# Start-up buffers of the shared causal-convolution up-projection that reuse memory of later buffers: ordering and reservation for the FFN and GDN forms

A Trainium2 kernel in raw Bass, reviewed for correctness before it was run.

## The reference

~~~python
import math
import jax, jax.numpy as jnp
from jax import lax
import numpy as np
D_MODEL = 1024
BATCH = 1
SEQ = 1024
DEPTH = 2
DEC_BATCH = 8
DEC_SEQ = 8
PAST_LEN = 1024
PAGE_SIZE = 128
N_EVEN = (DEPTH + 1) // 2
N_ODD = DEPTH // 2
H_A = 8
DH_A = 64
FOX_W = H_A * DH_A
Q_BLOCK = 128
H_B = 8
DH_B = 64
RW_W = H_B * DH_B
R_W = 64
R_A = 64
R_V = 32
R_G = 128
RW_GN_EPS = 64e-5
H_C = 8
DK_C = 128
DV_C = 128
GDN_K = H_C * DK_C
GDN_V = H_C * DV_C
GDN_QKV = 2 * GDN_K + GDN_V
CONV_C = 4
GDN_CHUNK = 64
D_FF = 2816
CONV_F = 3
EPS = 1e-6
FOX_COLS = 4 * FOX_W + H_A
RW_COLS = 3 * RW_W + R_W + R_A + R_G
EV_IN = FOX_COLS + RW_COLS
EV_MIX = FOX_W + RW_W
OD_IN = GDN_QKV + GDN_V + 2 * H_C
kernel_name = 'fox_rwkv7_gdn_convffn_hybrid_step'
F32 = jnp.float32
def rmsnorm(x, g, eps=EPS):
    xf = x.astype(F32)
    y = xf * lax.rsqrt(jnp.mean(xf * xf, axis=-1, keepdims=True) + eps)
    return (y * g.astype(F32)).astype(x.dtype)
def l2norm(x, eps=1e-6):
    xf = x.astype(F32)
    return xf * lax.rsqrt(jnp.sum(xf * xf, axis=-1, keepdims=True) + eps)
def split_cols(p, sizes):
    offs = [int(o) for o in np.cumsum(sizes)[:-1]]
    return jnp.split(p, offs, axis=-1)
def causal_dwconv(prev, x, w):
    width = w.shape[0]
    T = x.shape[1]
    xx = jnp.concatenate([prev.astype(x.dtype), x], axis=1)
    y = xx[:, 0:T] * w[0]
    for i in range(1, width):
        y = y + xx[:, i:i + T] * w[i]
    return y, xx[:, T:]
def fox_attend_prompt(q, k, v, logf):
    B, T, H, Dh = q.shape
    n_blk = T // Q_BLOCK
    scale = Dh ** -0.5
    Fk = jnp.cumsum(logf, axis=1).transpose(0, 2, 1)
    qb = q.reshape(B, n_blk, Q_BLOCK, H, Dh).transpose(1, 0, 2, 3, 4)
    Fqb = Fk.reshape(B, H, n_blk, Q_BLOCK).transpose(2, 0, 1, 3)
    kpos = jnp.arange(T)
    def one_block(args):
        qi, Fq, blk = args
        s = jnp.einsum('bqhd,bkhd->bhqk', qi, k, preferred_element_type=F32) * scale
        s = s + Fq[..., :, None] - Fk[..., None, :]
        qpos = blk * Q_BLOCK + jnp.arange(Q_BLOCK)
        s = jnp.where(kpos[None, :] <= qpos[:, None], s, -jnp.inf)
        p = jax.nn.softmax(s, axis=-1)
        return jnp.einsum('bhqk,bkhd->bqhd', p.astype(v.dtype), v)
    o = lax.map(one_block, (qb, Fqb, jnp.arange(n_blk)))
    return o.transpose(1, 0, 2, 3, 4).reshape(B, T, H, Dh)
def fox_attend_sample(q, k, v, logf, pool_k, pool_v, pool_lf, page_table):
    B, T, H, Dh = q.shape
    k_past = pool_k[page_table].reshape(B, -1, H, Dh)
    v_past = pool_v[page_table].reshape(B, -1, H, Dh)
    lf_past = pool_lf[page_table].reshape(B, -1, H)
    P = k_past.shape[1]
    k_all = jnp.concatenate([k_past.astype(k.dtype), k], axis=1)
    v_all = jnp.concatenate([v_past.astype(v.dtype), v], axis=1)
    Fk = jnp.cumsum(jnp.concatenate([lf_past.astype(F32), logf], axis=1), axis=1).transpose(0, 2, 1)
    Fq = Fk[..., P:]
    s = jnp.einsum('bqhd,bkhd->bhqk', q, k_all, preferred_element_type=F32) * (Dh ** -0.5)
    s = s + Fq[..., :, None] - Fk[..., None, :]
    mask = jnp.arange(P + T)[None, :] <= (P + jnp.arange(T))[:, None]
    p = jax.nn.softmax(jnp.where(mask, s, -jnp.inf), axis=-1)
    return jnp.einsum('bhqk,bkhd->bqhd', p.astype(v_all.dtype), v_all)
def rwkv7_scan(S0, r, w, k, v, a, b):
    def step(S, inp):
        rt, wt, kt, vt, at, bt = inp
        sa = jnp.einsum('bhij,bhj->bhi', S, at)
        S = S * wt[:, :, None, :] + sa[..., None] * bt[:, :, None, :] + vt[..., None] * kt[:, :, None, :]
        return S, jnp.einsum('bhij,bhj->bhi', S, rt)
    xs = tuple(t.transpose(1, 0, 2, 3) for t in (r, w, k, v, a, b))
    S, y = lax.scan(step, S0, xs)
    return y.transpose(1, 0, 2, 3), S
def rwkv7_mix(p, shift_prev, S0, v_first, e, W):
    B, T, _ = p.shape
    p_prev = jnp.concatenate([shift_prev[:, None, :].astype(p.dtype), p[:, :-1]], axis=1)
    ps = p + (p_prev - p) * W['rw_mu'][e]
    r, k, v, wd, ad, gd = split_cols(ps, [RW_W, RW_W, RW_W, R_W, R_A, R_G])
    w_log = -jax.nn.softplus(-(W['rw_w0'][e] + jnp.tanh(wd) @ W['rw_w2'][e]).astype(F32)) - 0.5
    decay = jnp.exp(-jnp.exp(w_log))
    a = jax.nn.sigmoid((W['rw_a0'][e] + ad @ W['rw_a2'][e]).astype(F32))
    g = jax.nn.sigmoid(gd) @ W['rw_g2'][e]
    if e == 0:
        v_first = v
    else:
        gate = jax.nn.sigmoid(W['rw_v0'][e - 1] + (v @ W['rw_v1'][e - 1]) @ W['rw_v2'][e - 1])
        v = v + (v_first - v) * gate
    hs = (B, T, H_B, DH_B)
    hw = (H_B, DH_B)
    rf = r.astype(F32).reshape(hs)
    kf = k.astype(F32).reshape(hs)
    vf = v.astype(F32).reshape(hs)
    af = a.reshape(hs)
    kk = l2norm(kf * W['rw_k_k'][e].reshape(hw))
    kf = kf * (1.0 + (af - 1.0) * W['rw_k_a'][e].reshape(hw))
    y, S = rwkv7_scan(S0.astype(F32), rf, decay.reshape(hs), kf, vf, -kk, kk * af)
    mu = jnp.mean(y, axis=-1, keepdims=True)
    var = jnp.mean(jnp.square(y - mu), axis=-1, keepdims=True)
    y = (y - mu) * lax.rsqrt(var + RW_GN_EPS)
    y = y * W['rw_ln_w'][e].reshape(hw) + W['rw_ln_b'][e].reshape(hw)
    y = y + jnp.sum(rf * kf * W['rw_r_k'][e], axis=-1, keepdims=True) * vf
    y = y.reshape(B, T, RW_W).astype(p.dtype) * g
    return y, p[:, -1], S, v_first
def gated_delta_chunked(q, k, v, g, beta, S0):
    B, T, H, Dk = q.shape
    Dv = v.shape[-1]
    C = math.gcd(T, GDN_CHUNK)
    N = T // C
    def chunks(t):
        return t.reshape(B, N, C, H, -1).transpose(1, 0, 3, 2, 4)
    qc, kc, vc = chunks(q), chunks(k), chunks(v)
    gc = g.reshape(B, N, C, H).transpose(1, 0, 3, 2)
    bc = beta.reshape(B, N, C, H).transpose(1, 0, 3, 2)
    G = jnp.cumsum(gc, axis=-1)
    tril = jnp.tril(jnp.ones((C, C), bool))
    strict = jnp.tril(jnp.ones((C, C), bool), -1)
    diff = G[..., :, None] - G[..., None, :]
    gamma = jnp.where(tril, jnp.exp(jnp.where(tril, diff, 0.0)), 0.0)
    kb = kc * bc[..., None]
    M = jnp.where(strict, jnp.einsum('nbhid,nbhjd->nbhij', kb, kc) * gamma, 0.0)
    eye = jnp.eye(C, dtype=F32)
    Tinv = lax.linalg.triangular_solve(eye + M, jnp.broadcast_to(eye, M.shape), left_side=True, lower=True)
    u = Tinv @ (vc * bc[..., None])
    wk = Tinv @ (kb * jnp.exp(G)[..., None])
    A = jnp.where(tril, jnp.einsum('nbhid,nbhjd->nbhij', qc, kc) * gamma, 0.0)
    def step(S, inp):
        qi, ki, ui, wi, Gi, Ai = inp
        v_new = ui - wi @ S
        o = (qi * jnp.exp(Gi)[..., None]) @ S + Ai @ v_new
        Gl = Gi[..., -1:]
        S = S * jnp.exp(Gl)[..., None] + jnp.einsum('bhcd,bhce->bhde', ki * jnp.exp(Gl - Gi)[..., None], v_new)
        return S, o
    S, o = lax.scan(step, S0, (qc, kc, u, wk, G, A))
    return o.transpose(1, 0, 3, 2, 4).reshape(B, T, H, Dv), S
def gdn_mix(p, conv_prev, S0, o_idx, W):
    B, T, _ = p.shape
    qkv, z, bl, al = split_cols(p, [GDN_QKV, GDN_V, H_C, H_C])
    qkv, new_conv = causal_dwconv(conv_prev, qkv, W['gdn_conv_w'][o_idx])
    qkv = jax.nn.silu(qkv)
    q, k, v = split_cols(qkv, [GDN_K, GDN_K, GDN_V])
    q = l2norm(q.reshape(B, T, H_C, DK_C)) * (DK_C ** -0.5)
    k = l2norm(k.reshape(B, T, H_C, DK_C))
    v = v.astype(F32).reshape(B, T, H_C, DV_C)
    beta = jax.nn.sigmoid(bl.astype(F32))
    g = -jnp.exp(W['gdn_A_log'][o_idx].astype(F32)) * jax.nn.softplus(al.astype(F32) + W['gdn_dt_bias'][o_idx])
    o, S = gated_delta_chunked(q, k, v, g, beta, S0.astype(F32))
    o = rmsnorm(o, W['gdn_norm_w'][o_idx]) * jax.nn.silu(z.astype(F32).reshape(B, T, H_C, DV_C))
    return o.reshape(B, T, GDN_V).astype(p.dtype), new_conv, S
def run_trunk(x, fox_past, rw_state, rw_shift, gdn_state, gdn_conv, ffn_conv, page_table, W):
    B, T, _ = x.shape
    fk, fv, flf, rwS, rwSh, gS, gCv, fCv = [], [], [], [], [], [], [], []
    v_first = None
    for layer in range(DEPTH):
        xn = rmsnorm(x, W['norm_mix'][layer])
        if layer % 2 == 0:
            e = layer // 2
            p = xn @ W['ev_w_in'][e]
            q, k, v, og, fl = split_cols(p[..., :FOX_COLS], [FOX_W, FOX_W, FOX_W, FOX_W, H_A])
            q = rmsnorm(q.reshape(B, T, H_A, DH_A), W['fox_q_gain'][e])
            k = rmsnorm(k.reshape(B, T, H_A, DH_A), W['fox_k_gain'][e])
            v = v.reshape(B, T, H_A, DH_A)
            logf = jax.nn.log_sigmoid(fl.astype(F32) + W['fox_b_f'][e])
            if fox_past is None:
                o = fox_attend_prompt(q, k, v, logf)
            else:
                o = fox_attend_sample(q, k, v, logf, fox_past[0][e], fox_past[1][e], fox_past[2][e], page_table)
            o_a = o.reshape(B, T, FOX_W) * jax.nn.sigmoid(og)
            o_b, sh, S, v_first = rwkv7_mix(p[..., FOX_COLS:], rw_shift[e], rw_state[e], v_first, e, W)
            mix = jnp.concatenate([o_a, o_b], axis=-1) @ W['ev_w_out'][e]
            fk.append(k)
            fv.append(v)
            flf.append(logf)
            rwS.append(S)
            rwSh.append(sh)
        else:
            o_idx = layer // 2
            p = xn @ W['od_w_in'][o_idx]
            o_c, cv, S = gdn_mix(p, gdn_conv[o_idx], gdn_state[o_idx], o_idx, W)
            mix = o_c @ W['od_w_out'][o_idx]
            gS.append(S)
            gCv.append(cv)
        x = x + mix
        xn = rmsnorm(x, W['norm_ffn'][layer])
        h = xn @ W['ffn_w_up'][layer]
        h, buf = causal_dwconv(ffn_conv[layer], h, W['ffn_conv_w'][layer])
        h = h + W['ffn_conv_b'][layer]
        u, gt = jnp.split(h, 2, axis=-1)
        x = x + (jax.nn.silu(gt) * u) @ W['ffn_w_down'][layer]
        fCv.append(buf)
    y = rmsnorm(x, W['norm_out'])
    return (y, jnp.stack(fk), jnp.stack(fv), jnp.stack(flf), jnp.stack(rwS), jnp.stack(rwSh),
            jnp.stack(gS), jnp.stack(gCv), jnp.stack(fCv))
def setup_inputs(seed: int = 0) -> dict:
    key = jax.random.key(seed)
    ks = iter(jax.random.split(key, 64))
    def nrm(shape, s=1.0):
        return s * jax.random.normal(next(ks), shape, F32)
    def uni(shape, lo, hi):
        return jax.random.uniform(next(ks), shape, F32, lo, hi)
    n_pages = PAST_LEN // PAGE_SIZE
    n_used = DEC_BATCH * n_pages
    n_pool = n_used + n_used // 4
    page_table = jax.random.permutation(next(ks), n_pool)[:n_used].reshape(DEC_BATCH, n_pages).astype(jnp.int32)
    dt = jnp.exp(uni((N_ODD, H_C), math.log(1e-3), math.log(1e-1)))
    d = D_MODEL
    return {
        'x_prompt': nrm((BATCH, SEQ, d)),
        'x_sample': nrm((DEC_BATCH, DEC_SEQ, d)),
        'cache_fox_k': nrm((N_EVEN, n_pool, PAGE_SIZE, H_A, DH_A)),
        'cache_fox_v': nrm((N_EVEN, n_pool, PAGE_SIZE, H_A, DH_A)),
        'cache_fox_logf': jax.nn.log_sigmoid(4.0 + nrm((N_EVEN, n_pool, PAGE_SIZE, H_A))),
        'state_rwkv': nrm((N_EVEN, DEC_BATCH, H_B, DH_B, DH_B), 0.5),
        'state_rwkv_shift': nrm((N_EVEN, DEC_BATCH, RW_COLS)),
        'state_gdn': nrm((N_ODD, DEC_BATCH, H_C, DK_C, DV_C), 0.1),
        'state_gdn_conv': nrm((N_ODD, DEC_BATCH, CONV_C - 1, GDN_QKV)),
        'state_ffn_conv': nrm((DEPTH, DEC_BATCH, CONV_F - 1, 2 * D_FF)),
        'page_table': page_table,
        'norm_mix': 1.0 + nrm((DEPTH, d), 0.05),
        'norm_ffn': 1.0 + nrm((DEPTH, d), 0.05),
        'norm_out': 1.0 + nrm((d,), 0.05),
        'ev_w_in': nrm((N_EVEN, d, EV_IN), d ** -0.5),
        'ev_w_out': nrm((N_EVEN, EV_MIX, d), EV_MIX ** -0.5),
        'fox_b_f': uni((N_EVEN, H_A), 2.0, 6.0),
        'fox_q_gain': 1.0 + nrm((N_EVEN, DH_A), 0.05),
        'fox_k_gain': 1.0 + nrm((N_EVEN, DH_A), 0.05),
        'rw_mu': uni((N_EVEN, RW_COLS), 0.0, 1.0),
        'rw_w0': uni((N_EVEN, RW_W), -6.0, -1.0),
        'rw_w2': nrm((N_EVEN, R_W, RW_W), 0.1 * R_W ** -0.5),
        'rw_a0': nrm((N_EVEN, RW_W), 0.1),
        'rw_a2': nrm((N_EVEN, R_A, RW_W), R_A ** -0.5),
        'rw_g2': nrm((N_EVEN, R_G, RW_W), R_G ** -0.5),
        'rw_k_k': 0.85 + nrm((N_EVEN, RW_W), 0.05),
        'rw_k_a': 1.0 + nrm((N_EVEN, RW_W), 0.05),
        'rw_r_k': nrm((N_EVEN, H_B, DH_B), 0.1),
        'rw_ln_w': 1.0 + nrm((N_EVEN, RW_W), 0.05),
        'rw_ln_b': nrm((N_EVEN, RW_W), 0.01),
        'rw_v0': 0.5 + nrm((N_EVEN - 1, RW_W), 0.1),
        'rw_v1': nrm((N_EVEN - 1, RW_W, R_V), RW_W ** -0.5),
        'rw_v2': nrm((N_EVEN - 1, R_V, RW_W), 0.1 * R_V ** -0.5),
        'od_w_in': nrm((N_ODD, d, OD_IN), d ** -0.5),
        'od_w_out': nrm((N_ODD, GDN_V, d), GDN_V ** -0.5),
        'gdn_conv_w': nrm((N_ODD, CONV_C, GDN_QKV), CONV_C ** -0.5),
        'gdn_A_log': jnp.log(uni((N_ODD, H_C), 1.0, 16.0)),
        'gdn_dt_bias': dt + jnp.log(-jnp.expm1(-dt)),
        'gdn_norm_w': 1.0 + nrm((N_ODD, DV_C), 0.05),
        'ffn_w_up': nrm((DEPTH, d, 2 * D_FF), d ** -0.5),
        'ffn_conv_w': nrm((DEPTH, CONV_F, 2 * D_FF), CONV_F ** -0.5),
        'ffn_conv_b': nrm((DEPTH, 2 * D_FF), 0.02),
        'ffn_w_down': nrm((DEPTH, D_FF, d), D_FF ** -0.5),
    }
def reference(x_prompt, x_sample, cache_fox_k, cache_fox_v, cache_fox_logf, state_rwkv, state_rwkv_shift,
              state_gdn, state_gdn_conv, state_ffn_conv, page_table, norm_mix, norm_ffn, norm_out,
              ev_w_in, ev_w_out, fox_b_f, fox_q_gain, fox_k_gain, rw_mu, rw_w0, rw_w2, rw_a0, rw_a2, rw_g2,
              rw_k_k, rw_k_a, rw_r_k, rw_ln_w, rw_ln_b, rw_v0, rw_v1, rw_v2, od_w_in, od_w_out, gdn_conv_w,
              gdn_A_log, gdn_dt_bias, gdn_norm_w, ffn_w_up, ffn_conv_w, ffn_conv_b, ffn_w_down):
    W = dict(norm_mix=norm_mix, norm_ffn=norm_ffn, norm_out=norm_out, ev_w_in=ev_w_in, ev_w_out=ev_w_out,
             fox_b_f=fox_b_f, fox_q_gain=fox_q_gain, fox_k_gain=fox_k_gain, rw_mu=rw_mu, rw_w0=rw_w0,
             rw_w2=rw_w2, rw_a0=rw_a0, rw_a2=rw_a2, rw_g2=rw_g2, rw_k_k=rw_k_k, rw_k_a=rw_k_a, rw_r_k=rw_r_k,
             rw_ln_w=rw_ln_w, rw_ln_b=rw_ln_b, rw_v0=rw_v0, rw_v1=rw_v1, rw_v2=rw_v2, od_w_in=od_w_in,
             od_w_out=od_w_out, gdn_conv_w=gdn_conv_w, gdn_A_log=gdn_A_log, gdn_dt_bias=gdn_dt_bias,
             gdn_norm_w=gdn_norm_w, ffn_w_up=ffn_w_up, ffn_conv_w=ffn_conv_w, ffn_conv_b=ffn_conv_b,
             ffn_w_down=ffn_w_down)
    Bp = x_prompt.shape[0]
    dt = x_prompt.dtype
    (y_prompt, fk_p, fv_p, flf_p, rw_p, rwsh_p, gdn_p, gcv_p, fcv_p) = run_trunk(
        x_prompt, None,
        jnp.zeros((N_EVEN, Bp, H_B, DH_B, DH_B), F32),
        jnp.zeros((N_EVEN, Bp, RW_COLS), dt),
        jnp.zeros((N_ODD, Bp, H_C, DK_C, DV_C), F32),
        jnp.zeros((N_ODD, Bp, CONV_C - 1, GDN_QKV), dt),
        jnp.zeros((DEPTH, Bp, CONV_F - 1, 2 * D_FF), dt),
        page_table, W)
    (y_sample, fk_s, fv_s, flf_s, rw_s, rwsh_s, gdn_s, gcv_s, fcv_s) = run_trunk(
        x_sample, (cache_fox_k, cache_fox_v, cache_fox_logf), state_rwkv, state_rwkv_shift,
        state_gdn, state_gdn_conv, state_ffn_conv, page_table, W)
    return (y_prompt, y_sample, fk_p, fv_p, flf_p, fk_s, fv_s, flf_s, rw_p, rw_s, rwsh_p, rwsh_s,
            gdn_p, gdn_s, gcv_p, gcv_s, fcv_p, fcv_s)
_drawn_inputs = setup_inputs
def setup_inputs(seed=0):
    import zlib
    import numpy as np
    out = dict(_drawn_inputs(seed))
    spreads = {}
    factors = {'cache_fox_logf': 5.414, 'fox_q_gain': 8.0, 'rw_w2': 8.0, 'rw_ln_b': 8.0}
    for name, (base, spread) in spreads.items():
        noise = np.random.default_rng([zlib.crc32(name.encode()), seed]).standard_normal(out[name].shape)
        drawn = base * np.exp(spread * noise) if base else spread * noise
        out[name] = __import__('jax').numpy.asarray(drawn.astype(out[name].dtype))
    for name, factor in factors.items():
        out[name] = (out[name] * factor).astype(out[name].dtype)
    return out
~~~

## The kernel before

This version failed with a data race:

~~~text
RaceCondition: Single-core race (core 0)
WRITE(fup0_first_room) without proper synchronization with prior op READ(fup0_first_room) which is PE instruction #6857, but this WRITE is only synchronized with PE instructions through #6834.
Prior Instruction I-10251 :  PE Matmult out=[dt.float32@fup0_dn0_set+440:[[512, 128], [1, 20]]] in=[dt.float32@trunk_ident_set:[[128, 20], [1, 20]], dt.float32@fup0_first_room_set+2816:[[5632, 20], [1, 128]]] start_tensor_calc=True stop_tensor_calc=True is_transpose=True tile_size=(32, 128) tile_position=(0, 0) 
Current Instruction I-11527 : DVE TensorReduce wait:S[fup0_sq_p]>=1 out=[dt.float32@fup0_first_room_set+2912:[[5632, 128], [1, 364]]] in=[dt.float32@fup0_first_sq0_set:[[2912, 128], [1, 364], [364, 8]]] op=AluOpType.add axis=AxisListType.X  update:S[fup0_reduced]++1
~~~

Parts that the change does not touch are left out, as marked.

~~~python
import math
from contextlib import ExitStack
import concourse.bass as bass
from concourse import mybir
F32 = mybir.dt.float32
F32R = mybir.dt.float32r
I32 = mybir.dt.int32
ACT = mybir.ActivationFunctionType
ALU = mybir.AluOpType
AX = mybir.AxisListType
P = 128
D = 1024
KD = D // P
SEQ = 1024
NB, TS = 8, 8
NS = NB * TS
NTOK = SEQ + NS
NT = SEQ // P
GROUPS = [(0, 364), (364, 364), (728, 360)]
GW = 364
H, DH = 8, 64
FOX_W = H * DH
FOX_COLS = 4 * FOX_W + H
RW_W = H * DH
R_W, R_A, R_G = 64, 64, 128
RW_COLS = 3 * RW_W + R_W + R_A + R_G
EV_IN = FOX_COLS + RW_COLS
PAST, PAGE = 1024, 128
NPG = PAST // PAGE
N_POOL = NB * NPG + NB * NPG // 4
DK = 128
GDN_W = H * DK
GDN_QKV = 3 * GDN_W
OD_IN = GDN_QKV + GDN_W + 2 * H
D_FF = 2816
NF = D_FF // P
EPS = 1e-6
RW_GN_EPS = 64e-5
RW_DECAY = -0.6065306597126334
NEG = -1e30
class Phase:
# ... lines 42 to 51 left out
    def sb(self, name, shape, dt=F32):
        return self.ctx.enter_context(self.nc.sbuf_tensor(f"{self.name}_{name}", shape, dt))
    def ps(self, name, shape, dt=F32):
        return self.ctx.enter_context(self.nc.psum_tensor(f"{self.name}_{name}", shape, dt))
    def sem(self, name):
        self.sems.append(self.nc.alloc_semaphore(name=f"{self.name}_{name}"))
# ... lines 58 to 93 left out
def front(nc, C, x, gain, xT, xh, xl, w, cw, n, dst, prw, keep):
    with Phase(nc, "p") as ph:
        N, NX, NBUF, NACC = NT + 1, 3, 2, 3
        loops, ragged = divmod(n - 2, 2)
        PIECES = KD // 2
# ... lines 99 to 359 left out
def store_y(nc, C, xT, gain, y):
    with Phase(nc, "sty") as ph:
# ... lines 362 to 370 left out
        N = NT + 1
# ... lines 372 to 421 left out
def project_rows(nc, name, xh, xl, rstd, w, cw, n, dst):
    with Phase(nc, name) as ph:
        loops, ragged = divmod(n, 2)
        NBUF, NACC = 2, 3
# ... lines 426 to 435 left out
        N = NT + 1
# ... lines 437 to 507 left out
def project_back(nc, name, srcs, mh, ml, w, xT):
    with Phase(nc, name) as ph:
        G = len(GROUPS)
# ... lines 511 to 532 left out
        @block.gpsimd
        def _(pool):
            pool.sem_inc(low, 2)
            def body(c, b, j):
                pool.wait_ge(w_in[b], j * 16 + 16)
                pool.wait_ge(summed, c * G + G)
                pool.sem_inc(pace, 1)
                pool.tensor_copy(wh[:, b], ws[:, b]).then_inc(high, 1)
                pool.wait_ge(high, c + 1)
                pool.tensor_tensor(wl[:, b], ws[:, b], wh[:, b], ALU.subtract).then_inc(low, 1)
            tiles(pool, body)
        @block.tensor
        def _(pe):
            pe.sem_inc(summed, 2 * G)
            def body(c, b, j):
                pe.wait_ge(low, c + 3)
                for g, (c0, w_) in enumerate(GROUPS):
                    pe.wait_ge(m_low, g + 1)
                    pe.wait_ge(added, c * G + (g + 1))
                    ps = acc[G * b + g][:, :w_]
                    for k in range(KD):
                        pe.matmul(ps, wh[:, b, k], mh[:, k, c0:c0 + w_], start=(k == 0), stop=False)
                        pe.matmul(ps, wh[:, b, k], ml[:, k, c0:c0 + w_], start=False, stop=False)
                        mm = pe.matmul(ps, wl[:, b, k], mh[:, k, c0:c0 + w_], start=False, stop=(k == KD - 1))
                    mm.then_inc(summed, 1)
            tiles(pe, body)
        @block.scalar
        def _(act):
            for c0, w_ in GROUPS:
                for k, src in mix_tiles(c0, w_):
                    ins = act.copy(mh[:, k, c0:c0 + w_], src)
                ins.then_inc(m_high, 1)
        @block.vector
        def _(dve):
            dve.sem_inc(added, 2 * G)
            for g, (c0, w_) in enumerate(GROUPS):
                dve.wait_ge(m_high, g + 1)
                for k, src in mix_tiles(c0, w_):
                    ins = dve.tensor_tensor(ml[:, k, c0:c0 + w_], src, mh[:, k, c0:c0 + w_], ALU.subtract)
                ins.then_inc(m_low, 1)
            def body(c, b, j):
                for g, (c0, w_) in enumerate(GROUPS):
                    dve.wait_ge(summed, c * G + (2 * G + g + 1))
                    x = xT[:, bass.ds(c, 1), c0:c0 + w_].rearrange("p o t -> p (o t)")
                    dve.tensor_tensor(x, acc[G * b + g][:, :w_], x, ALU.add).then_inc(added, 1)
            tiles(dve, body)
def store_tail(nc, C, name, tail, n_tiles, T1, new_p, new_s):
    rows = T1 * (1 + NB)
    with Phase(nc, name) as ph:
        tr = ph.sb("tr", [rows, n_tiles * P])
        pt = [ph.ps(f"pt{b}", [P, 512]) for b in range(2)]
        turned, copied, out = ph.sem("turned"), ph.sem("copied"), ph.sem("out")
        block = ph.block()
        n4 = n_tiles // 4
        @block.tensor
        def _(pe):
            for q in range(n4):
                if q >= 2:
                    pe.wait_ge(copied, q - 1)
                for f in range(4):
                    mm = pe.transpose(pt[q % 2][:rows, f * P:(f + 1) * P], tail[:, 4 * q + f, :], C["ident"][:])
                mm.then_inc(turned, 1)
        @block.scalar
        def _(act):
            for q in range(n4):
                act.wait_ge(turned, q + 1)
                act.copy(tr[:, q * 512:(q + 1) * 512], pt[q % 2][:rows, :]).then_inc(copied, 1)
        @block.sync
        def _(sp):
            sp.wait_ge(copied, n4)
            sp.dma_start(new_p, tr[:T1, :]).then_inc(out, 16)
            sp.dma_start(new_s.rearrange("b r f -> (b r) f"), tr[T1:, :]).then_inc(out, 16)
            sp.wait_ge(out, 32)
def conv_up(nc, C, name, xT, gain, xh, xl, rstd, w, taps, given, cw_sb, prev, tail, dst=None, wd=None):
    ffn = wd is not None
    T1 = taps - 1
    turns = (NF if ffn else GDN_QKV // P) // 2
    slots = [(s, half) for s in range(2) for half in range(2 if ffn else 1)]
    R = len(slots)
    SW = T1 + TS
    G = len(GROUPS)
    nw = taps + (1 if ffn else 0)
    N = NT + 1
    state, conv_w, conv_b = given
    n_tiles = prev.shape[1]
    n_state = NB * T1
    n_rows = n_state + nw
    per = 512 // n_rows
    SPLIT = 5
    with Phase(nc, name) as ph:
        ws = ph.sb("ws", [P, 2, KD, P])
        wh = ph.sb("wh", [P, 2, KD, P], F32R)
        wl = ph.sb("wl", [P, 2, KD, P], F32R)
        hp = ph.sb("hp", [P, 2, T1 + SEQ])
        hs = ph.sb("hs", [P, 2, NB, SW])
        cur = ph.sb("cur", [P, 2, nw])
        conv = ph.sb("conv", [P, 2, NTOK])
        with Phase(nc, name + "_first") as early:
            sq = [early.sb(f"sq{q}", [P, KD, GW]) for q in range(2)]
            room = early.sb("room", [P, 2 * NF * P])
        given_sb = room[:n_rows, :n_tiles * P]
        sq = [v[:] for v in sq] + [room[:, :KD * GW].rearrange("p (k t) -> p k t", k=KD)]
        total = room[:, KD * GW:KD * GW + NTOK]
        if ffn:
            gh = ph.sb("gh", [P, 2, NTOK], F32R)
            gl = ph.sb("gl", [P, 2, NTOK], F32R)
            dh = ph.sb("dh", [P, 2, D], F32R)
            dl = ph.sb("dl", [P, 2, D], F32R)
            gate = ph.sb("gate", [P, NTOK])
            ds = ph.sb("ds", [P, 2, D])
        rs = ph.sb("rs", [P, NTOK])
        diag = conv.rearrange("p b t -> p (b t)")[:, :N * P].rearrange("p (a t) -> p a t", t=P)
        g_sb = ph.sb("g", [P, KD])
        ms = ph.sb("ms", [P, N])
        acc = [ph.ps(f"acc{b}", [P, 512]) for b in range(2 * G)]
        dn = [ph.ps(f"dn{b}", [P, 512]) for b in range(2)]
        w_in = [ph.sem(f"w_in{b}") for b in range(2)]
        out = [ph.sem(f"out{b}") for b in range(2)]
        (high, low, staged, summed, evicted, tap0, tapped, silued, gated, g_high, g_low, d_in, d_high, d_low,
         down, added, zeroed, pace, step_sem) = (ph.sem(s) for s in (
             "high", "low", "staged", "summed", "evicted", "tap0", "tapped", "silued", "gated", "g_high", "g_low",
             "d_in", "d_high", "d_low", "down", "added", "zeroed", "pace", "tap_step"))
        (g_in, given_in, given_turned, given_set, x_high, x_low, sq_a, sq_p, reduced, filled, total_sum, meaned, rooted,
         diagonal, spread, rs_set) = (ph.sem(s) for s in (
             "g_in", "given_in", "given_turned", "given_set", "x_high", "x_low", "sq_a", "sq_p", "reduced", "filled",
             "total_sum", "meaned", "rooted", "diagonal", "spread", "rs_set"))
        segs = [(c, min(512, NTOK - c)) for c in range(0, NTOK, 512)]
        block = ph.block()
        wv = w.rearrange("(k p) c -> p k c", p=P)
        def turned_loop(eng, body):
            body(0, True)
            with eng.Fori(1, turns) as i:
                body(i, False)
        @block.sync
        def _(sp):
            def body(i, first):
                for r, (s, half) in enumerate(slots):
                    sp.wait_ge(low, i * R + (r + 1))
                    sp.dma_start(ws[:, r % 2], wv[:, :, bass.ds(i * (2 * P) + (s * P + half * D_FF), P)])\
                        .then_inc(w_in[r % 2], 16)
                if ffn:
                    sp.wait_ge(d_low, i + 1)
                    if first:
                        sp.wait_ge(total_sum, 1)
                    sp.dma_start(ds[:], wd[bass.ds(i * (2 * P), 2 * P), :].rearrange("(s p) c -> p s c", p=P))\
                        .then_inc(d_in, 16)
            turned_loop(sp, body)
        @block.gpsimd
        def _(pool):
            pool.sem_inc(low, 2)
            pool.sem_inc(d_low, 1)
            pool.memset(hp[:, :, 0:T1], 0.0).then_inc(zeroed, 1)
            pool.memset(ms[:], 1.0).then_inc(filled, 1)
            def squares():
                for g, (c0, w_) in enumerate(GROUPS):
                    if g == 2:
                        pool.wait_ge(given_turned, 1)
                    pool.tensor_tensor(sq[g][:, SPLIT:, :w_], xT[:, SPLIT:, c0:c0 + w_], xT[:, SPLIT:, c0:c0 + w_],
                                       ALU.mult).then_inc(sq_p, 1)
            def split(i, r):
                b = r % 2
                pool.wait_ge(w_in[b], i * (8 * R) + (16 * (r // 2) + 16))
                pool.wait_ge(summed, i * (R * G) + (r + 1) * G)
                pool.sem_inc(pace, 1)
                pool.tensor_copy(wh[:, b], ws[:, b]).then_inc(high, 1)
                pool.wait_ge(high, i * R + (r + 1))
                pool.tensor_tensor(wl[:, b], ws[:, b], wh[:, b], ALU.subtract).then_inc(low, 1)
            def body(i, first):
                if first:
                    split(i, 0)
                    squares()
                    split(i, 1)
                    pool.wait_ge(meaned, 1)
                    pool.tensor_tensor(rstd[:], ms[:], C["half"][:, :N], ALU.pow).then_inc(rooted, 1)
                    pool.wait_ge(given_set, 1)
                for r, (s, half) in enumerate(slots):
                    b = r % 2
                    if not first or r >= 2:
                        split(i, r)
                    pool.wait_ge(tapped, i * R + (r + 1))
                    pool.sem_inc(pace, 1)
                    tile = bass.ds(i * 2 + (s + half * NF), 1)
                    pool.tensor_copy(cur[:, b:b + 1, :], cw_sb[:, tile, :])
                    pool.tensor_copy(hs[:, b:b + 1, :, 0:T1], prev[:, tile, :].rearrange(
                        "p o (b r) -> p o b r", r=T1)).then_inc(staged, 1)
                if ffn:
                    pool.wait_ge(d_in, i * 16 + 16)
                    if not first:
                        pool.wait_ge(down, i * (KD * G))
                    else:
                        pool.wait_ge(reduced, G)
                    pool.sem_inc(pace, 1)
                    pool.tensor_copy(dh[:], ds[:]).then_inc(d_high, 1)
                    pool.wait_ge(d_high, i + 1)
                    pool.tensor_tensor(dl[:], ds[:], dh[:], ALU.subtract).then_inc(d_low, 1)
            turned_loop(pool, body)
        @block.tensor
        def _(pe):
            pe.sem_inc(summed, 2 * G)
            def turn_given():
                pe.wait_ge(given_in, 16 * (3 if ffn else 2))
                for f in range(n_tiles):
                    mm = pe.transpose(dn[f // per][:, f % per * n_rows:(f % per + 1) * n_rows],
                                      given_sb[:, f * P:(f + 1) * P], C["ident"][:n_rows, :n_rows])
                mm.then_inc(given_turned, 1)
            def sum_squares():
                pe.wait_ge(given_set, 1)
                pe.wait_ge(reduced, G)
                for t in range(N):
                    rows = P if t < NT else NS
                    mm = pe.matmul(dn[0][:rows, t:t + 1], total[:, t * P:t * P + rows], C["ones"][:, 0:1], start=True,
                                   stop=True)
                mm.then_inc(total_sum, 1)
            def spread_roots():
                pe.wait_ge(diagonal, 1)
                for q, (c0, w_) in enumerate(segs):
                    if q == 2:
                        pe.wait_ge(rs_set, 1)
                    for t in range(4 * q, min(4 * q + 4, N)):
                        rows = P if t < NT else NS
                        mm = pe.matmul(dn[(q + 1) % 2][:, t % 4 * P:t % 4 * P + rows], C["ones"][:rows, :],
# ... lines 754 to 758 left out
                for g, (c0, w_) in enumerate(GROUPS):
                    if first and r == 0:
                        pe.wait_ge(x_low, g + 1)
                    if first and r == 1 and g == 1:
                        sum_squares()
                    pe.wait_ge(evicted, i * (R * G) + (r * G + g + 1))
                    ps = acc[G * b + g][:, :w_]
                    for k in range(KD):
                        pe.matmul(ps, wh[:, b, k], xh[:, k, c0:c0 + w_], start=(k == 0), stop=False)
                        pe.matmul(ps, wh[:, b, k], xl[:, k, c0:c0 + w_], start=False, stop=False)
                        mm = pe.matmul(ps, wl[:, b, k], xh[:, k, c0:c0 + w_], start=False, stop=(k == KD - 1))
                    mm.then_inc(summed, 1)
            def down_products(i):
                pe.wait_ge(d_low, i + 2)
                pe.wait_ge(g_low, i * 2 + 2)
                for t in range(KD):
                    for g, (c0, w_) in enumerate(GROUPS):
                        m = t * G + g
                        pe.wait_ge(added, i * (KD * G) + (m + 1))
                        ps = dn[m % 2][:, :w_]
                        for s in range(2):
                            cols = slice(t * P, (t + 1) * P)
                            pe.matmul(ps, dh[:, s, cols], gh[:, s, c0:c0 + w_], start=(s == 0), stop=False)
                            pe.matmul(ps, dh[:, s, cols], gl[:, s, c0:c0 + w_], start=False, stop=False)
                            mm = pe.matmul(ps, dl[:, s, cols], gh[:, s, c0:c0 + w_], start=False, stop=(s == 1))
                        mm.then_inc(down, 1)
            def body(i, first):
                if first:
                    turn_given()
                for r in range(R):
                    if ffn and r == 2 and not first:
                        down_products(i - 1)
                    up(i, r, first)
                    if first and r == 1:
                        spread_roots()
            turned_loop(pe, body)
            if ffn:
                down_products(turns - 1)
        @block.scalar
        def _(act):
            with nc.allow_non_contiguous_dma(reason="a gain per partition"):
                act.dma_start(g_sb[:], gain.rearrange("(k p) -> p k", p=P)).then_inc(g_in, 16)
            act.dma_start(given_sb[:n_state], state.rearrange("b r f -> (b r) f")).then_inc(given_in, 16)
            act.dma_start(given_sb[n_state:n_state + taps], conv_w).then_inc(given_in, 16)
            if ffn:
                act.dma_start(given_sb[n_state + taps:n_rows], conv_b.unsqueeze(0)).then_inc(given_in, 16)
            for b in range(2):
                act.sem_inc(out[b], 16)
            act.wait_ge(g_in, 16)
            for g, (c0, w_) in enumerate(GROUPS):
                for k in range(KD):
                    ins = act.activation(xh[:, k, c0:c0 + w_], xT[:, k, c0:c0 + w_], ACT.Copy, scale=g_sb[:, k:k + 1])
                ins.then_inc(x_high, 1)
            for g, (c0, w_) in enumerate(GROUPS):
                if g == 2:
                    act.wait_ge(given_turned, 1)
                act.activation(sq[g][:, :SPLIT, :w_], xT[:, :SPLIT, c0:c0 + w_], ACT.Square).then_inc(sq_a, 1)
            act.wait_ge(given_turned, 1)
            for f0 in range(0, n_tiles, per):
                m = min(per, n_tiles - f0)
                v = dn[f0 // per][:, :m * n_rows].rearrange("p (f r) -> p f r", r=n_rows)
                act.copy(prev[:, f0:f0 + m, :], v[:, :, :n_state])
                ins = act.copy(cw_sb[:, f0:f0 + m, :], v[:, :, n_state:])
            ins.then_inc(given_set, 1)
            for q, (c0, w_) in enumerate(segs):
                act.wait_ge(spread, q + 1)
                act.copy(rs[:, c0:c0 + w_], dn[(q + 1) % 2][:, :w_]).then_inc(rs_set, 1)
            act.wait_ge(zeroed, 1)
            def body(i, first):
                for r, (s, half) in enumerate(slots):
                    b = r % 2
                    act.wait_ge(evicted, i * (R * G) + (2 * G + (r + 1) * G))
                    act.wait_ge(staged, i * R + (r + 1))
                    if ffn:
                        act.wait_ge(gated, i * 2 + (s + 1))
                    else:
                        act.wait_ge(out[b], i * 16 + 16)
                    bias = cur[:, b, taps:taps + 1] if ffn else 0.0
                    act.activation(conv[:, b, 0:SEQ], hp[:, b, 0:SEQ], ACT.Identity, bias=bias,
                                   scale=cur[:, b, 0:1])
                    act.activation(conv[:, b, SEQ:].rearrange("p (b t) -> p b t", t=TS), hs[:, b, :, 0:TS],
                                   ACT.Identity, bias=bias, scale=cur[:, b, 0:1]).then_inc(tap0, 1)
                    if not ffn:
                        act.wait_ge(tapped, i * R + (r + 3))
                        act.activation(conv[:, b, :], conv[:, b, :], ACT.Silu).then_inc(silued, 1)
                        act.wait_ge(silued, i * R + (r + 1))
                        act.dma_start(dst[bass.ds(i * 2 + r, 1), :, :].rearrange("o p t -> p (o t)"),
                                      conv[:, b, :]).then_inc(out[b], 16)
                    elif half:
                        act.wait_ge(tapped, i * R + (r + 3))
                        act.activation(gate[:], conv[:, 1, :], ACT.Silu).then_inc(silued, 1)
                        act.wait_ge(gated, i * 2 + (s + 2))
                        if not first:
                            act.wait_ge(down, i * (KD * G))
                        act.copy(gh[:, s, :], gate[:]).then_inc(g_high, 1)
            turned_loop(act, body)
            if not ffn:
                for b in range(2):
                    act.wait_ge(out[b], 16 * turns + 16)
        @block.vector
        def _(dve):
            dve.sem_inc(evicted, 2 * G)
            dve.sem_inc(tapped, 2)
            dve.wait_ge(g_in, 16)
            for g, (c0, w_) in enumerate(GROUPS):
                dve.wait_ge(x_high, g + 1)
                for k in range(KD):
                    ins = dve.scalar_tensor_tensor(xl[:, k, c0:c0 + w_], xT[:, k, c0:c0 + w_], g_sb[:, k:k + 1],
                                                   xh[:, k, c0:c0 + w_], ALU.mult, ALU.subtract)
                ins.then_inc(x_low, 1)
            for g, (c0, w_) in enumerate(GROUPS):
                dve.wait_ge(sq_a, g + 1)
                dve.wait_ge(sq_p, g + 1)
                dve.tensor_reduce(total[:, c0:c0 + w_], sq[g][:, :, :w_].rearrange("p k t -> p t k"), AX.X, ALU.add)\
                    .then_inc(reduced, 1)
            dve.wait_ge(filled, 1)
            dve.wait_ge(total_sum, 1)
            dve.tensor_scalar(ms[:, :NT], dn[0][:, :NT], 1.0 / D, EPS, ALU.mult, ALU.add)
            dve.tensor_scalar(ms[:NS, NT:], dn[0][:NS, NT:N], 1.0 / D, EPS, ALU.mult, ALU.add).then_inc(meaned, 1)
            dve.wait_ge(rooted, 1)
            dve.tensor_tensor(diag[:], bc(C["ident"][:], 1, N), bc(rstd[:], 2, P), ALU.mult).then_inc(diagonal, 1)
            dve.wait_ge(zeroed, 1)
            dve.wait_ge(rs_set, len(segs))
            if ffn:
                dve.sem_inc(gated, 1)
                dve.sem_inc(added, 2)
            step = Chain(dve, step_sem, per=R * (T1 - 1))
            def evict(i, r):
                b = r % 2
                dve.wait_ge(tapped, i * R + (r + 1))
                for g, (c0, w_) in enumerate(GROUPS):
                    dve.wait_ge(summed, i * (R * G) + (2 * G + r * G + g + 1))
                    wp = min(w_, SEQ - c0)
                    ins = dve.tensor_tensor(hp[:, b, T1 + c0:T1 + c0 + wp], acc[G * b + g][:, :wp],
                                            rs[:, c0:c0 + wp], ALU.mult)
                    if wp < w_:
                        ins = dve.tensor_tensor(hs[:, b, :, T1:], acc[G * b + g][:, wp:w_].rearrange(
                            "p (b t) -> p b t", t=TS), rs[:, SEQ:].rearrange("p (b t) -> p b t", t=TS), ALU.mult)
                    ins.then_inc(evicted, 1)
            def taps_of(i, r, s, half):
                b = r % 2
                dve.wait_ge(tap0, i * R + (r + 1))
                tile = bass.ds(i * 2 + (s + half * NF), 1)
                dve.tensor_copy(tail[:, tile, 0:T1], hp[:, b:b + 1, SEQ:SEQ + T1])
                dve.tensor_copy(tail[:, tile, T1:].rearrange("p o (b r) -> p o b r", r=T1),
                                hs[:, b:b + 1, :, TS:TS + T1])
                cp, cs = conv[:, b, 0:SEQ], conv[:, b, SEQ:].rearrange("p (b t) -> p b t", t=TS)
                for j in range(1, taps):
                    dve.scalar_tensor_tensor(cp, hp[:, b, j:j + SEQ], cur[:, b, j:j + 1], cp, ALU.mult, ALU.add)
                    ins = dve.scalar_tensor_tensor(cs, hs[:, b, :, j:j + TS], cur[:, b, j:j + 1], cs,
                                                   ALU.mult, ALU.add)
                    if j < taps - 1:
                        step(ins)
                ins.then_inc(tapped, 1)
            def add_down(i):
                for m in range(KD * G):
                    t, g = divmod(m, G)
                    c0, w_ = GROUPS[g]
                    dve.wait_ge(down, i * (KD * G) + (m + 1))
                    dve.tensor_tensor(xT[:, t, c0:c0 + w_], dn[m % 2][:, :w_], xT[:, t, c0:c0 + w_],
                                      ALU.add).then_inc(added, 1)
            def body(i, first):
                step.turn(i)
                for r, (s, half) in enumerate(slots):
                    evict(i, r)
                    if ffn and r == 1 and not first:
                        add_down(i - 1)
                    taps_of(i, r, s, half)
                    if half:
                        dve.wait_ge(silued, i * 2 + (s + 1))
                        if s or not first:
                            dve.wait_ge(g_low, i * 2 + s)
                        dve.tensor_tensor(gate[:], gate[:], conv[:, 0, :], ALU.mult).then_inc(gated, 1)
                        dve.wait_ge(g_high, i * 2 + (s + 1))
                        dve.tensor_tensor(gl[:, s, :], gate[:], gh[:, s, :], ALU.subtract).then_inc(g_low, 1)
                step.close()
            turned_loop(dve, body)
            if ffn:
                add_down(turns - 1)
def fox_prep(nc, C, p, q_gain, k_gain, b_f, qkA, sog, qTs, kTs, lfs, fk, fv, flf):
    A = DH + 2
    N = NT + 1
    with Phase(nc, "fxp") as ph:
        pf = ph.sb("pf", [P, 2, 2 * FOX_W])
        gains = ph.sb("gains", [P, 2, DH])
        bf = ph.sb("bf", [P, H])
        sq = ph.sb("sq", [P, 2, 2 * H * DH])
        ss, ms, rstd = (ph.sb(n, [P, 2 * H]) for n in ("ss", "ms", "rstd"))
        fl, nab, l1, lf = (ph.sb(n, [P, N, H]) for n in ("fl", "nab", "l1", "lf"))
        qa = ph.sb("qa", [P, 2, 2 * H, A])
        qs = ph.sb("qs", [P, 2 * H, DH])
        ps = ph.ps("ps", [P, 4, 4, P])
        psF = ph.ps("psF", [P, 512])
        F = ph.sb("F", [P, 2, NT, H])
        pf_in = [ph.sem(f"pf_in{b}") for b in range(2)]
        outs = [ph.sem(f"outs{b}") for b in range(2)]
        (params_in, fv_out, sog_in, fl_in, zeroed, nabbed, logged, lf_done, lf_out, summed, squared, meaned,
         rooted, scaled, gained, turned, stored_a, stored_d, dve_step, act_step) = (ph.sem(s) for s in (
             "params_in", "fv_out", "sog_in", "fl_in", "zeroed", "nabbed", "logged", "lf_done", "lf_out", "summed",
             "squared", "meaned", "rooted", "scaled", "gained", "turned", "stored_a", "stored_d",
             "dve_step", "act_step"))
        block = ph.block()
        def rows_of(i):
            return P if i < NT else NS
        def rows_out(i):
            return qa[:, i % 2] if i < NT else qs[:NS]
        @block.sync
        def _(sp):
            sp.dma_start(gains[:, 0, :], q_gain.partition_broadcast(P)).then_inc(params_in, 16)
            sp.dma_start(gains[:, 1, :], k_gain.partition_broadcast(P)).then_inc(params_in, 16)
            for i in range(N):
                r = rows_of(i)
                if i >= 2:
                    sp.wait_ge(scaled, i - 1)
                sp.dma_start(pf[:r, i % 2, :], p[i * P:i * P + r, 0:2 * FOX_W]).then_inc(pf_in[i % 2], 16)
                if i == 1:
                    sp.dma_start(fv, p[:, 2 * FOX_W:3 * FOX_W]).then_inc(fv_out, 16)
                    sp.dma_start(sog[:, 0:NT, :], p[0:SEQ, 3 * FOX_W:4 * FOX_W].rearrange("(n p) c -> p n c", p=P))\
                        .then_inc(sog_in, 16)
                    sp.dma_start(sog[:NS, NT, :], p[SEQ:, 3 * FOX_W:4 * FOX_W]).then_inc(sog_in, 16)
            sp.wait_ge(lf_done, 1)
# ... lines 980 to 1094 left out
def fox_prompt(nc, C, spare, qkA, sog, fv, mixT):
    A = DH + 2
    U = 2 * NT
    with Phase(nc, "fx") as ph:
# ... lines 1099 to 1108 left out
        S = [ph.ps(f"S{b}", [P, 2, 512]) for b in range(2)]
# ... lines 1110 to 1127 left out
        def _(pe):
# ... lines 1129 to 1132 left out
            def score(i, u):
# ... lines 1134 to 1137 left out
                L = (qt + 1) * P
# ... lines 1139 to 1179 left out
        def _(act):
            act.sem_inc(expd, 2)
            act.sem_inc(mixed, 1)
            def exp(i, u):
                L = (u % NT + 1) * P
# ... lines 1185 to 1204 left out
        def _(dve):
# ... lines 1206 to 1213 left out
            def maximum(i, u):
                L = (u % NT + 1) * P
# ... lines 1216 to 1243 left out
def fox_sample(nc, C, qTs, kTs, lfs, sog, fv, pool_k, pool_v, pool_lf, page_table, mixT, back):
    HQ = H * TS
    NK = PAST + TS
    with Phase(nc, "fs") as ph:
# ... lines 1248 to 1262 left out
        F = ph.sb("F", [HQ, NK])
# ... lines 1264 to 1274 left out
        S = ph.ps("S", [P, 1024])
        L = ph.ps("L", [P, 1024])
        N = ph.ps("N", [P, 512])
        O = ph.ps("O", [P, 512])
# ... lines 1279 to 1443 left out
GROUP = 4
# ... lines 1445 to 1500 left out
def inverse_dve(dve, C, I, s, PS, T, levels, i, between=None):
# ... lines 1502 to 1504 left out
    for l in range(levels):
        for g in range(2):
            n = 2 * l + g
            X, XT = I["X"][g], I["XT"][g]
# ... lines 1509 to 1521 left out
def rwkv_weights(ph):
    R = {n: ph.sb(n, [P, RW_W]) for n in ("k_k", "k_a", "r_k", "ln_w", "ln_b", "g2")}
# ... lines 1524 to 1527 left out
def rwkv(nc, C, sample, R, prw, state_in, shift_in, W, mixT, state_out, shift_out):
    T = NS if sample else P
    NSEQ = NB if sample else 1
# ... lines 1531 to 1533 left out
    PR = H // 2
    with Phase(nc, "rs" if sample else "rw") as ph:
# ... lines 1536 to 1557 left out
        LB, LK = (ph.sb(n, [T, H, 2, T]) for n in ("LB", "LK"))
        u0, u = (ph.sb(n, [T, RW_W]) for n in ("u0", "u"))
        S = ph.sb("S", [P, NSEQ, PR, P])
# ... lines 1561 to 1566 left out
        I = inverse_buffers(ph, T)
        PS = ph.ps("PS", [P, 8, 512])
# ... lines 1569 to 1949 left out
RW_BASE = 16
RW_NBLK = P // RW_BASE
RW_TOP = 3
def rwkv_prompt(nc, C, R, prw, scr, W, spare, mixT, state_out, shift_out):
    PR = H // 2
    HB = P // 2
    TOP, NBLK, BASE = RW_TOP, RW_NBLK, RW_BASE
    blocks_d, x_d, xt_d = scr
    V0 = 2 * RW_W
    LOW = slice(3 * RW_W, RW_COLS)
    with Phase(nc, "rw") as ph:
        carve = Carve(spare)
        XX = carve(3, 2, GROUP * P)
        arT = [carve(PR, 2, P) for _ in range(3)]
        LBA = [carve(H, P) for _ in range(2)]
# ... lines 1965 to 1975 left out
        NL = [[ph.sb(f"NL{q}{g}", [P, GROUP, P]) for g in range(2)] for q in range(2)]
        PX = [ph.sb(f"PX{g}", [P, GROUP, P]) for g in range(2)]
# ... lines 1978 to 1992 left out
        PS = ph.ps("PS", [P, 8, 512])
# ... lines 1994 to 2726 left out
BASE = 16
NBLK = P // BASE
ROWS = NBLK * H
TOP = 3
def gdn_prompt(nc, C, K, qkv, zba, rowg, scr, norm_w, mixT, state_out):
    HF = GROUP
    HB = P // 2
    blocks_d, x_d, xt_d = scr
    with Phase(nc, "gd") as ph:
# ... lines 2736 to 2738 left out
        E = ph.sb("E", [P, H, P])
        LAK = [ph.sb(f"LAK{b}", [P, H, P]) for b in range(2)]
        low = ph.sb("low", [P, H, HB])
        LAQ = [ph.sb(f"LAQ{b}", [P, H, P]) for b in range(4)]
        ke = [ph.sb(f"ke{b}", [P, H, DK]) for b in range(2)]
        vb = [ph.sb(f"vb{b}", [P, H, DK]) for b in range(2)]
        XX = ph.sb("XX", [P, 3, 2, HF * P])
        NL = [[ph.sb(f"NL{q}{g}", [P, HF, P]) for g in range(2)] for q in range(2)]
        PX = [ph.sb(f"PX{g}", [P, HF, P]) for g in range(2)]
# ... lines 2748 to 2756 left out
        PS = ph.ps("PS", [P, 8, 512])
# ... lines 2758 to 3307 left out
def gdn(nc, C, sample, qkv, zba, beta, gate, norm_w, state_in, mixT, state_out):
    T = NS if sample else P
    NSEQ = NB if sample else 1
# ... lines 3311 to 3313 left out
    with Phase(nc, "gs" if sample else "gd") as ph:
# ... lines 3315 to 3335 left out
        LA = ph.sb("LA", [T, H, 2, T])
        S = ph.sb("S", [P, NSEQ, H, DK])
# ... lines 3338 to 3340 left out
        I = inverse_buffers(ph, T)
        PS = ph.ps("PS", [P, 8, 512])
# ... lines 3343 to 3625 left out
def trunk(nc, I, O, scratch):
# ... lines 3627 to 3629 left out
    with Phase(nc, "trunk") as top:
        C = {k: top.sb(k, [P, P]) for k in ("ident", "ones", "tri", "half", "blk", "blk_low", "blk_tri")}
        C["join"] = top.sb("join", [P, 7, P])
        xT = top.sb("xT", [P, KD, NTOK])
        x_kept = nc.dram_tensor("x_kept", (P, KD * NTOK), F32, kind="Internal").ap()
# ... lines 3635 to 3641 left out
        with Phase(nc, "even_mix") as ph:
            rwT = ph.sb("rwT", [P, KD // 2, NTOK])
            W = {n: I["rw_" + n][0] for n in ("mu", "w0", "w2", "a0", "a2", "g2", "k_k", "k_a", "ln_w", "ln_b")}
            W["r_k"] = I["rw_r_k"][0].rearrange("h d -> (h d)")
            scr = [nc.dram_tensor(n, (RW_NBLK, H, RW_BASE, RW_BASE), F32, kind="Internal").ap()
                   for n in ("rw_blocks_d", "rw_x_d", "rw_xt_d")]
            with Phase(nc, "rwt") as rp:
                R = rwkv_weights(rp)
# ... lines 3650 to 3678 left out
        with Phase(nc, "odd_mix") as ph:
            mixT = ph.sb("mixT", [P, KD, NTOK])
            with Phase(nc, "odd_gdn") as pg:
                beta, gate = (pg.sb(n, [P, NT + 1, H]) for n in ("beta", "gate"))
                with Phase(nc, "odd_gp") as pp:
                    K = {"eg": pp.sb("eg", [P, 3, NT, H]), "nG": pp.sb("nG", [P, NT, H]),
                         "nbeta": pp.sb("nbeta", [P, NT, H]), "join": pp.sb("join", [P, 2, P]),
                         "blk16": pp.sb("blk16", [P, P])}
                    rowg = nc.dram_tensor("rowg", (NT * H, P), F32, kind="Internal").ap()
                    gdn_gates(nc, C, zba, I["gdn_A_log"][0], I["gdn_dt_bias"][0], beta, gate, K, rowg)
                    scr = [nc.dram_tensor(n, (NBLK, H, BASE, BASE), F32, kind="Internal").ap()
# ... lines 3690 to 3696 left out
def conv_ffn(nc, C, layer, I, O, xT, parts):
    with Phase(nc, f"ffn{layer}") as ph:
        xh, xl = parts(ph)
        n, T1 = 2 * NF, 2
        prev = ph.sb("prev", [P, n, NB * T1])
        tail = ph.sb("tail", [P, n, (NB + 1) * T1])
# ... lines 3703 to 3708 left out
_INS = ["x", "cache_fox_k", "cache_fox_v", "cache_fox_logf", "state_rwkv", "state_rwkv_shift", "state_gdn",
# ... lines 3710 to 3713 left out
_OUTS = {"y": (NTOK, D), "fk": (NTOK, FOX_W), "fv": (NTOK, FOX_W), "flf": (NTOK, H), "rw_p": (H, DH, DH),
# ... lines 3715 to 3717 left out
def kernel(**inputs):
# ... lines 3719 to 3728 left out
    I = {n: nc.dram_tensor("in_" + n, arrays[n].shape, mybir.dt.from_np(arrays[n].dtype), kind="ExternalInput").ap()
         for n in _INS}
    O = {n: nc.dram_tensor("out_" + n, shape, F32, kind="ExternalOutput").ap() for n, shape in _OUTS.items()}
    scratch = [nc.dram_tensor(n, shape, F32, kind="Internal").ap() for n, shape in (
# ... lines 3733 to 3745 left out
~~~

## The change

`conv_up` takes its start-up buffers (two square buffers and `room`, which holds the packed given rows, the third square buffer and the row totals) from a short-lived phase, so that the FFN's gate and down-projection buffers can take the same bytes later. The change makes the vector engine wait until the tensor engine has transposed the given rows out of `room` before it writes the totals there. In the GDN form, which has no FFN buffers to cover that region, it reserves an equal span so that `rs`, `g` and `ms` fall outside it.

~~~diff
--- before.py
+++ after.py
@@ -639,8 +639,10 @@
             dh = ph.sb("dh", [P, 2, D], F32R)
             dl = ph.sb("dl", [P, 2, D], F32R)
             gate = ph.sb("gate", [P, NTOK])
             ds = ph.sb("ds", [P, 2, D])
+        else:
+            ph.sb("first_held", [P, 2 * KD * GW + 2 * NF * P])
         rs = ph.sb("rs", [P, NTOK])
         diag = conv.rearrange("p b t -> p (b t)")[:, :N * P].rearrange("p (a t) -> p a t", t=P)
         g_sb = ph.sb("g", [P, KD])
         ms = ph.sb("ms", [P, N])
@@ -865,8 +867,9 @@
                 for k in range(KD):
                     ins = dve.scalar_tensor_tensor(xl[:, k, c0:c0 + w_], xT[:, k, c0:c0 + w_], g_sb[:, k:k + 1],
                                                    xh[:, k, c0:c0 + w_], ALU.mult, ALU.subtract)
                 ins.then_inc(x_low, 1)
+            dve.wait_ge(given_turned, 1)
             for g, (c0, w_) in enumerate(GROUPS):
                 dve.wait_ge(sq_a, g + 1)
                 dve.wait_ge(sq_p, g + 1)
                 dve.tensor_reduce(total[:, c0:c0 + w_], sq[g][:, :, :w_].rearrange("p k t -> p t k"), AX.X, ALU.add)\
~~~

## The check

The check is the build for the chip, then a run in the instruction-level simulator with its race detector on. The run must end, and the outputs must be finite and agree with the reference within bounds. The ways it can end:

A. it passes
B. a data race: two accesses to the same memory (SBUF, PSUM or DRAM) that nothing orders, a PSUM bank conflict among them
C. a semaphore race: a wait that different increments can meet, or an increment or clear that is not ordered with a wait and can change what the wait sees
D. deadlock or hang: instructions wait on each other for ever, whether the build finds the cycle, the simulator stops, or the run times out
E. NaN or inf turns up in an output or on the way
F. wrong values: finite, but they differ from the reference by more than the check allows
G. a read of memory that was never written or still holds another tile's data, or an access out of bounds
H. the build refuses the kernel: no space, an operand or instruction that the hardware rules do not allow, or a check of the builder such as low-precision accumulation
I. the chip stops the program with an error

## The review, before the run

Layout, in bytes per partition from where `early` began, assuming the allocator reuses freed space in stack order.
- Start-up: `sq0` 0–11648, `sq1` 11648–23296, `room` 23296–45824. Within `room`, `sq[2]` is 23296–34944 and `total` is 34944–39296. In the FFN, `given_sb` covers all of `room`.
- FFN: `gh` 0–8704, `gl` to 17408, `dh` to 25600, `dl` to 33792, `gate` to 38144, `ds` to 46336.
- `rs`, `g` and `ms` follow at 46336, clear of `room`.

**The reported race.** The reduce writes `total` from element 2912, while the transpose with f = 22 reads elements 2816–2944 of `given_sb`. `dve.wait_ge(given_turned, 1)` now precedes all three reduces. The increment sits on the last transpose, so every transpose is covered. PE waited for all of `given_in` first, so the given DMAs are ordered as well. In GDN, `given_sb` has 3072 columns and also overlaps `total`; the same wait serves.

**Deadlock from the new wait.** `turn_given` is the first work in PE's first body and needs only the ACT DMAs, issued at the start. DVE has already produced `x_low`. No cycle.

**Later FFN writers over start-up bytes, first trip:**
- `ds` overlaps the end of `given_sb` and of `total`. SP waits `total_sum`, which follows the transposes, the reduces and PE's reads of `total`. Safe.
- `dh` and `dl` overlap `sq1` and `sq[2]`. Pool waits `reduced` ≥ 3, and it waited `given_turned` in `squares`. DVE had waited `sq_a` and `sq_p`, so ACT's writes are covered. Safe.
- `gate` overlaps the end of `sq[2]` and most of `total`. ACT waits `tapped` ≥ 4, which DVE reaches only after `total_sum`, so PE's read is finished. Safe.
- `gh` overlaps `sq0`. ACT waits `gated`, which is later than every reduce. Safe.
- `gl` overlaps `sq0` and `sq1`. DVE did those reads itself and has since waited `total_sum`, which follows `reduced`. Safe.

**GDN form.** `first_held` has 2·8·364 + 5632 = 11456 floats, or 45824 bytes, exactly the start-up span. Without it, `rs` and then `g` and `ms` would land inside `sq0`, and the squares would overwrite `g` and `ms` while they are live. With it, nothing later lies there.

**Space.** The FFN form needs about 211.2 KB by the visible buffers, and it already built. GDN has smaller `prev`, `tail` and `cw_sb` (about 1.4 KB less), and its reserved span is 512 bytes less than the FFN buffers. It therefore ends about 1.8 KB below the FFN form, unless the hidden odd-layer lines hold something extra. The skill's SBUF page gives about 208 KiB usable, which is 212992 bytes.

**Semaphore counts.** `summed` and `evicted` start at 6, `tapped` and `low` at 2, `d_low` at 1. PE's first two turns need `evicted` up to 6. `split(0,1)` needs `summed` ≥ 6 and `split(0,2)` needs 9, which the first up-product supplies. SP's second `ds` load needs `d_low` ≥ 2, which the first `dl` supplies. All can be met.

**PSUM.** Six `acc` banks plus two `dn` banks fill all eight. `sum_squares` waits `given_set` before it reuses `dn[0]`. The third spread segment waits `rs_set` before reusing `dn[1]`. `down_products` waits on `added`, which DVE seeds only after all `rs_set`. Safe.

**Uninitialised reads.** The groups 364 + 364 + 360 cover all 1088 totals. `ms` is filled with 1.0 before the partial last column is written. All rows of `given_sb` are loaded.

**Numerics.** The change adds a wait and a reservation and does not touch the arithmetic.

**Least trusted place.** The start-up buffers are used after their phase has closed, so safety rests on the allocator's placement. The code past the first reduce was not reached in the failing run. Hidden odd-layer allocations are the other open point.

Chances: A 0.77, B 0.09, C 0.01, D 0.02, E 0.01, F 0.03, G 0.02, H 0.04, I 0.01.

Forecast: A

## The result

The version passed the check. It also gave the right result on a Trainium2 chip.

## Why

The failing run pins the first hazard. PE's transpose with f = 22 wrote `dn` at offset 440 = 22·20 and read `room` columns 2816–2944. DVE's first reduce wrote `total` from column 2912. `given_sb` and `total` are both views of `room`, and the reduce waited only for the squares, so nothing tied it to the transposes.

`dve.wait_ge(given_turned, 1)` closes this. PE increments `given_turned` on the last transpose of `turn_given`, so the wait covers all 44 FFN tiles and all 24 GDN tiles. It stands before the loop. The engines that write `sq[2]` already wait `given_turned` at `g == 2`, and that protects the third reduce through `sq_a` and `sq_p`. Putting the new wait at `g == 2` would have left the reported write, which is `g == 0`, unordered.

The wait adds no cycle. In code order PE runs `turn_given` first, needing only the DMAs that ACT issues at its start. DVE reaches its wait later, after `x_low`.

The FFN buffers then take the start-up bytes. If freed space is reused in order, each first write has an order:
- `ds` lies over the end of `given_sb` and `total`. SP has `if first: sp.wait_ge(total_sum, 1)`, which follows PE's reads of `total`.
- `dh` and `dl` lie over `sq1` and `sq[2]`. Pool has `pool.wait_ge(reduced, G)`, which is all three reduces. Its earlier wait for `meaned` also follows them, through `total_sum`.
- `gate` lies over the end of `sq[2]` and most of `total`. ACT waits for `tapped` ≥ 4 from a start of 2, so two tap rounds, and DVE starts those only after `total_sum` and all `rs_set`.
- `gh` and `gl` come after `gated`, later still.

In the GDN form the FFN buffers are absent. `first_held` takes 2·8·364 + 5632 = 11456 floats, or 45824 bytes, exactly `sq0`, `sq1` and `room` together. Without it `rs` would begin at the start of `sq0`, and `g` and `ms` would follow at bytes 4352 and 4384. ACT's share of the first squares covers bytes 0–7280 there, while DVE may still be reading `g_sb` and Pool fills `ms`. Holding only the two square buffers would also fail: `g` would then fall inside `given_sb`, and two unordered DMAs would write the same bytes. Both cases are reasoned, not run.

Space holds. The FFN buffers with their outer phases, taking for those declared in left-out lines (`xh`, `xl`, `cw_sb`, `rstd`) the shapes that their use implies, sum to 211256 bytes, under the about 208 KiB that the Trainium skill's SBUF page gives as usable. The GDN form ends about 1.8 KB lower by the same count.

Some things are not settled. The passing run has both edits together, and no run shown has only one. The earlier run stopped in `fup0`, so it says nothing of the GDN form without `first_held`. The placement is inferred from declaration order, since the allocator and the end of `Phase` are not printed.

## On a chip

The race detector checks the order that the program states, and a chip run adds one set of timings; this version gave the right result there too. A vector-engine result read by the next vector instruction with no semaphore can be stale on silicon, according to the Trainium skill's VectorE page. The chip run does not show how other timings would behave.

## The review in hindsight

The forecast was right. Two steps decided it. The first was placing each later buffer in bytes over the start-up span and naming a wait for its first writer. The second was seeing that the new wait precedes "all three reduces" and that the increment sits on the last transpose. Matching `first_held` to the span at 45824 bytes closed the GDN half.

Two statements could be more exact. "Without it, `rs` and then `g` and `ms` would land inside `sq0`, and the squares would overwrite `g` and `ms`" is right, and it is ACT's share that does it: Pool's part of the first squares begins at slice `SPLIT`, byte 7280, past both. The space figure "about 211.2 KB by the visible buffers" is given without its sum and is set beside a limit in KiB and bytes. The sum does come to 211256 bytes once `xh`, `xl`, `cw_sb` and `rstd`, whose declarations are left out, are given the shapes that their use implies, so the conclusion stands.

## What to carry to other kernels

When one buffer carries several views, list every writer and reader by column range and partitions and require an order, by a wait or an explicit drain, for each overlapping pair from different engines that has a write in it, including the view that is written earliest and not only the one that looks reused. When later buffers are meant to cover released memory, check every form of a shared function: a branch that leaves those buffers out lets whatever is declared next fall into the released bytes. Count the reservation in elements against the released span, and recount the total against the SBUF limit.
